# A change to a kernel

A Trainium2 kernel in raw Bass. Each change is traced through the code before it is run; then its result is given, and at the end why.

## The inputs

From the reference program:

~~~python
D_MODEL = 2048
BATCH = 1
SEQ = 512
DEPTH = 1
DEC_BATCH = 8
DEC_SEQ = 1
PAST_LEN = 256
PAGE_SIZE = 128
HEAD_DIM = 64
N_HEADS = 16
D_ATTN = N_HEADS * HEAD_DIM
D_CONV = D_MODEL - D_ATTN
CONV_W = 3
DIL_STEPS = 128
DILATIONS = (1, 4, 16)
WINDOWS = tuple(DIL_STEPS * d for d in DILATIONS)
W_MAX = max(WINDOWS)
N_BUCKETS = 32
MAX_EXACT = N_BUCKETS // 2
MAX_DIST = W_MAX
D_FF = ((8 * D_MODEL + 2) // 3 + 255) // 256 * 256
D_PLE = 256
EPS = 1e-6
SPLITS = [D_ATTN, 2 * D_ATTN, 3 * D_ATTN, 3 * D_ATTN + D_CONV, 3 * D_ATTN + 2 * D_CONV]
D_IN = 3 * D_ATTN + 3 * D_CONV
kernel_name = "hymba_dilated_swa_shortconv_step"
_drawn_inputs = setup_inputs
def setup_inputs(seed: int = 0) -> dict:
    key = jax.random.key(seed)
    ks = jax.random.split(key, 24)
    f32 = jnp.float32
    nrm = lambda k, shape, s=1.0: jax.random.normal(k, shape, f32) * s
    gain = lambda k, shape: 1.0 + 0.05 * jax.random.normal(k, shape, f32)
    L_buf = min(W_MAX, PAST_LEN)
    return {
        "x_prompt": nrm(ks[0], (BATCH, SEQ, D_MODEL)),
        "x_sample": nrm(ks[1], (DEC_BATCH, DEC_SEQ, D_MODEL)),
        "p_prompt": nrm(ks[2], (DEPTH, BATCH, SEQ, D_PLE)),
        "p_sample": nrm(ks[3], (DEPTH, DEC_BATCH, DEC_SEQ, D_PLE)),
        "cache_k": nrm(ks[4], (DEPTH, DEC_BATCH, L_buf, N_HEADS, HEAD_DIM)),
        "cache_v": nrm(ks[5], (DEPTH, DEC_BATCH, L_buf, N_HEADS, HEAD_DIM)),
        "state_conv": nrm(ks[6], (DEPTH, DEC_BATCH, CONV_W - 1, D_CONV)),
        "rel_bias": nrm(ks[7], (N_BUCKETS, N_HEADS), 0.5),
        "g_mix": gain(ks[8], (DEPTH, D_MODEL)),
        "w_in": nrm(ks[9], (DEPTH, D_MODEL, D_IN), D_MODEL ** -0.5),
        "q_norm": gain(ks[10], (DEPTH, HEAD_DIM)),
        "k_norm": gain(ks[11], (DEPTH, HEAD_DIM)),
        "conv_w": nrm(ks[12], (DEPTH, CONV_W, D_CONV), CONV_W ** -0.5),
        "g_attn_out": gain(ks[13], (DEPTH, D_ATTN)),
        "g_conv_out": gain(ks[14], (DEPTH, D_CONV)),
        "w_out": nrm(ks[15], (DEPTH, D_ATTN + D_CONV, D_MODEL), (D_ATTN + D_CONV) ** -0.5),
        "g_ffn": gain(ks[16], (DEPTH, D_MODEL)),
        "w_gate": nrm(ks[17], (DEPTH, D_MODEL, D_FF), D_MODEL ** -0.5),
        "w_up": nrm(ks[18], (DEPTH, D_MODEL, D_FF), D_MODEL ** -0.5),
        "w_down": nrm(ks[19], (DEPTH, D_FF, D_MODEL), D_FF ** -0.5),
        "g_ple": gain(ks[20], (DEPTH, D_MODEL)),
        "w_ple_gate": nrm(ks[21], (DEPTH, D_MODEL, D_MODEL), D_MODEL ** -0.5),
        "w_ple_proj": nrm(ks[22], (DEPTH, D_PLE, D_MODEL), D_PLE ** -0.5),
    }
def setup_inputs(seed=0):
    import zlib
    import numpy as np
    out = dict(_drawn_inputs(seed))
    spreads = {}
    factors = {'g_ple': 21.502}
    for name, (base, spread) in spreads.items():
        noise = np.random.default_rng([zlib.crc32(name.encode()), seed]).standard_normal(out[name].shape)
        drawn = base * np.exp(spread * noise) if base else spread * noise
        out[name] = __import__('jax').numpy.asarray(drawn.astype(out[name].dtype))
    for name, factor in factors.items():
        out[name] = (out[name] * factor).astype(out[name].dtype)
    return out
~~~

## The kernel

This version passes the check below. Parts that the changes do not touch are left out, as marked.

~~~python
from contextlib import ExitStack
import numpy as np
import concourse.bass as bass
from concourse import mybir
F32 = mybir.dt.float32
F32R = mybir.dt.float32r
ALU = mybir.AluOpType
ACT = mybir.ActivationFunctionType
X = mybir.AxisListType.X
P = 128
D_MODEL, SEQ, DEC, PAST = 2048, 512, 8, 256
HEADS, HD = 16, 64
# ... lines 13 to 16 left out
DIL_STEPS, DILATIONS = 128, (1, 4, 16)
EPS = 1e-6
MASKED = -1e30
T = SEQ + DEC
HALF = T // 2
# ... lines 22 to 26 left out
UNIT = KU * P
RAW, HILO = 2, 4
KP2 = KT // 2
EARLY = KP2 // 2
FT = D_FF // P
PAIRS = FT
TURN = 4
# ... lines 34 to 43 left out
U_ATTN = U_CONV + KT
U_G = U_ATTN + KT
# ... lines 46 to 53 left out
T_ATTN = T_CONV + KT
T_D = T_ATTN + KT
T_PLE = T_D + CHUNKS * KT
T_GATE = T_PLE + KT
ROWS = dict(mix=0, ffn=KT, ple=2 * KT, attn=3 * KT, conv=3 * KT + KA, taps=3 * KT + KA + KC)
# ... lines 59 to 66 left out
N_X, N_CONV, N_ATTN, N_FFN, N_PLE = range(1, 6)
CONSTANTS = 13
PIECES = 8
# ... lines 70 to 78 stand in the diff
    large = MAX_EXACT + (np.log(n.astype(np.float32) / MAX_EXACT)
                         / np.float32(np.log(MAX_DIST / MAX_EXACT)) * (BUCKETS - MAX_EXACT)).astype(np.int32)
    bucket = np.where(dist < MAX_EXACT, dist, np.minimum(large, BUCKETS - 1))
    count = sum(((dist >= 0) & (dist % d == 0) & (dist <= d * DIL_STEPS)).astype(int) for d in DILATIONS)
    table = np.zeros((BUCKETS + 1, BIAS_W), np.float32)
    for x in range(BIAS_W):
        if count[x]:
# ... lines 86 to 90 left out
class Span:
    def __init__(self, first, per=0, turn=0):
        assert first % HILO == 0 and per % HILO == 0
        self.first, self.per, self.turn = first, per, turn
    def count(self, u):
        return self.turn * self.per + (self.first + u + 1)
    def landed(self, u):
        first = self.first - G_UNITS if self.first >= U_D else self.first
        return self.turn * (16 * self.per // RAW) + 16 * ((first + u) // RAW + 1)
def build(nc, cache_k, cache_v, state_conv, rel_bias, w_in, w_out, w_down, w_ple_gate, w_gate, w_up,
# ... lines 101 to 108 left out
    def sem(name):
        return ctx.enter_context(nc.semaphore(name))
# ... lines 111 to 113 left out
    whi = sb("whi", [P, HILO, UNIT], F32R)
    wlo = sb("wlo", [P, HILO, UNIT], F32R)
# ... lines 116 to 118 left out
    rstd = sb("rstd", [P, T])
    gsq = sb("gsq", [P, T])
    tmp = sb("tmp", [P, 4, T])
# ... lines 122 to 131 left out
    hid = sb("hid", [P, KT, T], scope=lower)
# ... lines 133 to 175 left out
    t_even = sb("t_even", [P, 4, HALF], scope=gu)
# ... lines 177 to 187 left out
    sig_t = sb("sig_t", [P, 2, T], scope=upper)
    up_t = sb("up_t", [P, 2, T], scope=upper)
# ... lines 190 to 194 left out
    after = ExitStack()
    proj = sb("proj", [P, KT, T], scope=after)
    after.close()
    block_11, block_21, block_12 = (blocks[:, n, :] for n in range(3))
    sum_1, sum_2 = wraw[:, 0, :], wraw[:, 1, :]
    t_odd = tmp[:, 0:2, :].rearrange("p a t -> p (a t)").rearrange("p (n h) -> p n h", h=HALF)
    def halves(tile):
        return tile.rearrange("p (h t) -> p h t", h=2)
    third = (halves(acc_attn), halves(rstd[:, :]))
    def sums_of(p):
        if p == KP2 - 2:
            return [third[0][:, 0, :], third[0][:, 1, :], third[1][:, 0, :], third[1][:, 1, :]]
        return [(t_odd if p % 2 and p < KP2 - 1 else t_even)[:, n, :] for n in range(4)]
    def sum_groups(p):
# ... lines 209 to 215 stand in the diff
    def mixed(t):
        return (slots_c if t < KT // 2 else slots_a)[:, t % (KT // 2), :, :]
# ... lines 218 to 234 left out
    aux = ctx.enter_context(nc.psum_tensor("aux", [P, 4, 512], F32))
    BANK_S, BANK_D, BANK_T, BANK_O = range(4)
    def bank(at):
        return acc[:, at[0], at[1], 0:HALF]
# ... lines 239 to 247 stand in the diff
    aux_sum = (aux.rearrange("p b f -> p (b f)")[:, 0:2 * (1024 - HALF)]
               .rearrange("p (h t) -> p h t", h=2)[:, :, 0:HALF])
    landed = [sem(f"unit_landed{i}") for i in range(RAW)]
    s_whi = sem("weights_hi_written")
    s_wlo = sem("weights_split")
    s_unit = sem("unit_multiplied")
    s_read = sem("product_read")
# ... lines 255 to 287 left out
    s_nsum, s_nroot, s_ninv = sem("norm_summed"), sem("norm_root"), sem("norm_rstd")
    l_res = [sem(f"residual_landed{i}") for i in range(2)]
    s_h = sem("h_tile_summed")
    s_hsq, s_hsum = sem("h_tile_squared"), sem("h_squares_added")
    s_sig, s_f, s_fhi = sem("sigmoid"), sem("hidden_step"), sem("hidden_hi")
    d_h = [sem(f"h_stored{g}") for g in range(4)]
    d_fhi, d_flo = sem("hidden_hi_stored"), [sem(f"hidden_lo_stored{i}") for i in range(2)]
    l_f0 = [sem(f"first_hidden_landed{n}") for n in range(DOWN[0][0])]
    l_f = [[sem(f"hidden_landed{c}_{part}") for part in range(len(DOWN[c]))] for c in range(CHUNKS)]
    l_11, l_21, l_12 = sem("block11_landed"), sem("block21_landed"), sem("block12_landed")
    l_22 = [sem(f"block22_landed{i}") for i in range(2)]
    s_minus = sem("odd_columns_negated")
# ... lines 300 to 307 stand in the diff
    d_last = sem("last_y_stored")
    s_half, s_hscaled, s_hsig, s_hprod, s_hy = (sem("last_half_multiplied"), sem("last_half_scaled"), sem("last_half_sigmoid"),
                                                sem("last_half_times_p"), sem("last_half_added"))
    d_y = sem("y_stored")
    s_freed, s_passed = sem("sync_waits_passed"), sem("pool_waits_passed")
    FIRST = Span(0)
    block = ctx.enter_context(nc.Block())
    @block.sync
    def _(sp):
        def load(at, u, w, k0, nk, tile, width=P):
            if not (at.first + u < RAW):
                sp.wait_ge(s_wlo, at.count(u) - RAW)
                sp.sem_inc(s_freed, 1)
            sp.dma_start(wraw[:, u % RAW, 0:nk * width],
                         w[bass.ds(tile, 1), :, k0 * width:(k0 + nk) * width].squeeze(0)).then_inc(landed[u % RAW], 16)
        def load_x(g):
            sp.dma_start(hid[:, g * XP:(g + 1) * XP, :], x_tiles[:, g * XP:(g + 1) * XP, :]).then_inc(l_x[g], 16)
        def pair(at, j, first=False):
# ... lines 326 to 334 left out
        pair(FIRST, 0, first=True)
# ... lines 336 to 342 left out
        with sp.Fori(0, KT // 4) as i:
# ... lines 344 to 346 left out
        def block(to, w, row, parity, tile, landed_at):
            sp.dma_start(to, w[bass.ds(tile + row, 1), :, parity * UNIT:(parity + 1) * UNIT].squeeze(0)
# ... lines 349 to 366 stand in the diff
                else:
                    block(block_22(0), w_gate, 1, 1, i * 2 + 2, l_22[0])
        sp.wait_ge(s_o, 2 * KA)
        sp.wait_ge(s_out, 4 * KA)
        block_pair(0, first=True)
        with sp.Fori(1, PAIRS // 2 - 1) as i:
            block_pair(i)
        block_pair(PAIRS // 2 - 1, last=True)
# ... lines 375 to 377 left out
        sp.wait_ge(s_wlo, U_D)
        sp.wait_ge(s_sum, 4 * PAIRS)
        sp.wait_ge(d_fhi, 16 * 2)
        sp.wait_ge(d_flo[0], 16)
        sp.wait_ge(d_flo[1], 16)
# ... lines 383 to 385 left out
            load_hidden(0, n)
        for m in range(2, KT):
# ... lines 388 to 394 stand in the diff
                load_hidden(1, m - 5)
            if m == 12:
                sp.wait_ge(d_fhi, 16 * (PAIRS // 2))
                sp.wait_ge(d_flo[0], 16 * (PAIRS // 4))
                sp.wait_ge(d_flo[1], 16 * (PAIRS // 4))
# ... lines 400 to 422 left out
    def _(pe):
        mm = nc.tensor.matmul
        def unit(at, u, operand, tiles, slot, first, last, ready=None, between=None, n0=0, signal=True, to=None):
            pe.wait_ge(s_wlo, at.count(u))
            to = acc_of(slot) if to is None else to
            for n, kt in enumerate(tiles):
# ... lines 429 to 432 left out
                w_h = whi[:, u % HILO, (n0 + n) * P:(n0 + n + 1) * P]
                w_l = wlo[:, u % HILO, (n0 + n) * P:(n0 + n + 1) * P]
                x = operand(kt)
                begin, end = first and n == 0, last and n == len(tiles) - 1
# ... lines 437 to 452 left out
        def products(out, hi, lo, rhi, rlo, begin, end):
            mm(out, hi, rhi, start=begin, stop=False)
            mm(out, hi, rlo, start=False, stop=False)
            return mm(out, lo, rhi, start=False, stop=end)
# ... lines 457 to 580 left out
        at = Span(U_CONV)
# ... lines 582 to 590 left out
        pe.wait_ge(s_ninv, N_CONV)
# ... lines 592 to 596 left out
        for i in range(2, KT):
# ... lines 598 to 602 left out
            else:
                pe.wait_ge(s_read, T_CONV + i - 1)
# ... lines 605 to 610 left out
        with pe.Fori(0, 4) as i:
            at = Span(U_ATTN, 4, i)
# ... lines 613 to 675 stand in the diff
        for r in range(TURN):
            gate_up(Span(U_G), 0, r, fresh=True)
        with pe.Fori(1, PAIRS // TURN) as it:
            for r in range(TURN):
                gate_up(Span(U_G, 7 * TURN, it), it, r)
        def down_units(c, part):
            n0 = sum(DOWN[c][:part])
# ... lines 683 to 691 stand in the diff
            for b in range(4):
                pe.wait_ge(s_read, i * 4 + (T_D + b - 3))
                unit(Span(U_D, 4, i), b, *down_units(0, 0), b % 2, True, True, to=first_down(b))
        for c in range(1, CHUNKS):
            with pe.Fori(0, KT // 2) as i:
                at = Span(U_CHUNK[c], 4, i)
                pe.wait_ge(l_f[c][0], 16 * DOWN[c][0])
                for b in range(2):
                    pe.wait_ge(s_read, i * 2 + (T_D + c * KT + b - 1))
# ... lines 701 to 704 left out
        at = Span(U_PLE)
        for i in range(KT // PT):
            pe.wait_ge(s_wlo, at.count(i))
            for n in range(PT):
# ... lines 709 to 711 left out
                if m >= 2:
                    pe.wait_ge(s_read, T_PLE + m - 3)
# ... lines 714 to 720 stand in the diff
                done.then_inc(s_unit if n == PT - 1 else s_pm, 1)
        pe.wait_ge(s_x, 3 * KT)
        pe.wait_ge(s_sqs, SQ_PLE)
        pe.wait_ge(s_read, T_PLE + KT - 2)
        spread_sum(ones, acc_h).then_inc(s_nsum, 1)
        def gate(i, last_turn=False):
            at = Span(U_GATE, 4, i)
            for b in range(2):
                pe.wait_ge(s_read, i * 2 + (T_GATE + b - 1))
# ... lines 730 to 736 left out
        at = Span(U_GATE + KT * 2 - 4)
        pe.wait_ge(s_wlo, at.count(3))
        for h in range(2):
            out, side = acc_of(1)[:, h, :], slice(h * HALF, (h + 1) * HALF)
            for part in range(2):
                for n in range(KU):
                    w_h = whi[:, (2 + part) % HILO, n * P:(n + 1) * P]
                    w_l = wlo[:, (2 + part) % HILO, n * P:(n + 1) * P]
# ... lines 745 to 749 left out
    def _(act):
        on = nc.scalar.activation
        def split(at, u, width=UNIT):
# ... lines 753 to 825 left out
        def pair(at, j, a, last=False):
# ... lines 827 to 872 left out
        at = Span(U_CONV)
        act.wait_ge(s_conv, KC)
        conv_hi(KC - 1)
        for i in range(KT):
            if i == 0:
                act.wait_ge(s_nsum, N_CONV)
                on(gsq[:, 0:QB], aux[:, BANK_D, 0:QB], ACT.Sqrt, bias=EPS, scale=1.0 / D_CONV)
                on(gsq[0:DEC, QB:QB + 1], aux[0:DEC, BANK_D, QB:QB + 1], ACT.Sqrt, bias=EPS, scale=1.0 / D_CONV
                   ).then_inc(s_nroot, 1)
# ... lines 882 to 892 left out
            if i == KT - 1:
                act.wait_ge(s_nsum, N_ATTN)
                root_of(rstd_attn, D_ATTN).then_inc(s_nroot, 1)
        def block_hi(at, it, r, v):
            w = 7 * r + v
            nn = it * 4 + r
# ... lines 899 to 913 stand in the diff
            act.wait_ge(s_h, KT + 2 * p + 2)
            if p >= 2:
                act.wait_ge(s_parts, 4 * (p - 1))
            g0 = ROWS["ffn"] + 2 * p
            on(b12[:, p % 2, :], hid[:, 2 * p, HALF:T], ACT.Copy, scale=cols[:, g0:g0 + 1]).then_inc(s_b12, 1)
        def even_top_hi(p):
            g0 = ROWS["ffn"] + 2 * p
            return on(part_hi(p, 0, 1).squeeze(1), hid[:, 2 * p, 0:HALF], ACT.Copy, scale=cols[:, g0:g0 + 1])
        def odd_hi(p):
            g1 = ROWS["ffn"] + 2 * p + 1
# ... lines 924 to 929 left out
        def square_h(i):
# ... lines 931 to 933 left out
            on(acc_h if i == 0 else gsq[:, :], hid[:, i, :], ACT.Square).then_inc(s_hsq, 1)
# ... lines 935 to 947 left out
        act.wait_ge(s_unit, U_G)
# ... lines 949 to 952 left out
        half_scaled(KP2 - 1)
        for p in range(EARLY, KP2):
# ... lines 955 to 958 left out
        block_hi(Span(U_G), 0, 0, HILO)
        sums_hi(EARLY + 3)
# ... lines 961 to 986 stand in the diff
                    block_hi(at, it, (w + HILO) // 7, (w + HILO) % 7)
                elif not last:
                    block_hi(at, it, TURN, w + HILO - 7 * TURN)
                else:
                    split(Span(U_D), w + HILO - 7 * TURN, DOWN[0][0] * P)
# ... lines 992 to 1006 stand in the diff
            on(sig_t[:, :, :].bitcast(F32R), source, ACT.Copy).then_inc(s_fhi, 1)
        for r in range(TURN):
            gate_up(Span(U_G), 0, r, fresh=True)
        with act.Fori(1, PAIRS // TURN - 1) as it:
            for r in range(TURN):
                gate_up(Span(U_G, 7 * TURN, it), it, r)
        it = PAIRS // TURN - 1
# ... lines 1014 to 1016 left out
        def first_copy(i, b):
            m = i * 4 + b
            act.wait_ge(s_unit, m + (U_D + 1))
            on(halves(hid[:, m, :]), first_down(b), ACT.Copy).then_inc(s_read, 1)
# ... lines 1021 to 1027 left out
        act.wait_ge(s_f, PAIRS // 2 * 3)
# ... lines 1029 to 1071 left out
    def _(dve):
        V = nc.vector
        def split(at, u, width=UNIT):
# ... lines 1075 to 1077 left out
        def scaled(out, slot, by, source=None):
# ... lines 1079 to 1295 left out
        def pair(at, j, a, last=False):
# ... lines 1297 to 1333 left out
        at = Span(U_CONV)
        for i in range(KT):
# ... lines 1336 to 1349 left out
            scaled(act_t[:, :], i % 2, rstd, spare if i == 2 else None).then_inc(s_read, 1)
            dve.wait_ge(s_read, T_CONV + i + 1)
# ... lines 1352 to 1354 left out
            V.tensor_tensor(hid[:, m, :], act_t[:, :], res[:, i % 2, :], ALU.add).then_inc(s_h, 1)
# ... lines 1356 to 1367 left out
            if i == KT - 1:
                dve.wait_ge(s_nroot, N_ATTN)
                V.reciprocal(rstd_attn[:, :], rstd_attn[:, :]).then_inc(s_ninv, 1)
# ... lines 1371 to 1409 stand in the diff
            dve.wait_ge(s_b12, p + 1)
            dve.wait_ge(s_h, KT + 2 * p + 2)
            g0 = cols[:, ROWS["ffn"] + 2 * p:ROWS["ffn"] + 2 * p + 1]
            g1 = cols[:, ROWS["ffn"] + 2 * p + 1:ROWS["ffn"] + 2 * p + 2]
            to, half, g1_minus = sums_of(p), b12[:, p % 2, :], odd_minus[:, p:p + 1]
            V.scalar_tensor_tensor(to[1], hid[:, 2 * p, 0:HALF], g0, half, ALU.mult, ALU.subtract
                                   ).then_inc(s_parts, 1)
# ... lines 1417 to 1426 stand in the diff
            return V.scalar_tensor_tensor(part_lo(p, 0, 1).squeeze(1), hid[:, 2 * p, 0:HALF], g0,
                                          part_hi(p, 0, 1).squeeze(1).bitcast(F32), ALU.mult, ALU.subtract)
        def odd_lo(p):
            g1 = cols[:, ROWS["ffn"] + 2 * p + 1:ROWS["ffn"] + 2 * p + 2]
            return V.scalar_tensor_tensor(part_lo(p, 1, 3), halves(hid[:, 2 * p + 1, :]), g1,
                                          part_hi(p, 1, 3).bitcast(F32), ALU.mult, ALU.subtract)
# ... lines 1433 to 1437 left out
        def square_added(m):
# ... lines 1439 to 1441 left out
            V.tensor_tensor(acc_h, acc_h, gsq[:, :], ALU.add).then_inc(s_hsum, 1)
        V.tensor_scalar(odd_minus[:, :], cols[:, ROWS["ffn"]:ROWS["ffn"] + KT].rearrange("p (n a) -> p n a", a=2)[:, :, 1],
                        -1.0, None, ALU.mult).then_inc(s_minus, 1)
        dve.wait_ge(s_ninv, N_ATTN)
# ... lines 1446 to 1466 left out
        dve.wait_ge(d_h[0], 16)
# ... lines 1468 to 1474 left out
        dve.wait_ge(d_h[1], 16)
        sums_lo(EARLY)
        sums_lo(EARLY + 1)
        parts_added(KP2 - 1)
        dve.wait_ge(d_h[2], 16)
        dve.wait_ge(s_lo_b, EARLY)
        sums_lo(EARLY + 2)
        sums_lo(EARLY + 3)
# ... lines 1483 to 1488 stand in the diff
            V.tensor_tensor(gate_set, gate_set, up_t[:, :, :], ALU.mult).then_inc(s_f, 1)
        def hidden_lo(i, gate_set):
            dve.wait_ge(s_fhi, i + 1)
# ... lines 1492 to 1532 stand in the diff
                    blocks_ahead(at, it, (w + HILO) // 7, (w + HILO) % 7)
                elif not last:
# ... lines 1535 to 1545 stand in the diff
            for r in range(TURN):
                gate_up(Span(U_G, 7 * TURN, it), it, r)
# ... lines 1548 to 1553 stand in the diff
            for b in range(4):
                split(Span(U_D, 4, i), HILO + b, DOWN[0][0] * P)
        for b in range(4):
            split(Span(U_CHUNK[1] - 4), HILO + b)
        for c in range(1, CHUNKS):
# ... lines 1559 to 1563 left out
            def down_pair(c, i, final=False):
# ... lines 1565 to 1567 left out
                for b in range(2):
                    m = i * 2 + b
                    dve.wait_ge(s_unit, at.count(2 + b))
                    if c == 2:
                        dve.wait_ge(s_h, m + (2 * KT + 1))
                    else:
                        dve.wait_ge(s_read, m + (T_D + (c - 1) * KT + 1))
                    V.tensor_tensor(halves(hid[:, m, :]), acc_of(b), halves(hid[:, m, :]), ALU.add).then_inc(s_read, 1)
                    split(at, HILO + 2 + b)
                    if c == 1:
                        dve.wait_ge(s_read, m + (T_D + KT + 1))
                        dve.wait_ge(l_res[b], i * 16 + (16 * (KT // 2) + 16))
                        V.tensor_tensor(hid[:, m, :], res[:, b, :], hid[:, m, :], ALU.add).then_inc(s_h, 1)
                    if c == CHUNKS - 1 and not final:
                        ple_lo(m)
            def ple_lo(m):
                slot = slots_b[:, bass.ds(m + 1, 1), :, :].squeeze(1)
                dve.wait_ge(s_xhi, m + (2 * KT + 1))
                V.scalar_tensor_tensor(slot[:, 1, :], hid[:, m, :], cols[:, bass.ds(m + ROWS["ple"], 1)],
                                       slot[:, 0, :].bitcast(F32), ALU.mult, ALU.subtract).then_inc(s_x, 1)
# ... lines 1588 to 1590 left out
            else:
                with dve.Fori(0, KT // 2 - 1) as i:
                    down_pair(c, i)
                down_pair(c, KT // 2 - 1, final=True)
        for u in range(KT // PT):
            for n in range(PT):
                if n == PT - 1:
                    dve.wait_ge(s_unit, U_PLE + u + 1)
# ... lines 1599 to 1605 stand in the diff
                    ple_lo(KT - 3 + m)
        split(Span(U_PLE), KT // PT - 1 + HILO)
        dve.wait_ge(s_nroot, N_PLE)
        V.reciprocal(rstd[:, :], rstd[:, :]).then_inc(s_ninv, 1)
        dve.wait_ge(s_ninv, N_PLE)
        def gate(i, first_turn=False, last_turn=False):
            at = Span(U_GATE, 4, i)
            for b in range(2):
# ... lines 1614 to 1616 left out
                if last_turn and b == 1:
                    dve.wait_ge(s_y, m * 2)
                    for h in range(2):
                        side = slice(h * HALF, (h + 1) * HALF)
                        dve.wait_ge(s_half, h + 1)
                        V.tensor_tensor(res[:, 0, side], acc_of(1)[:, h, :], rstd[:, side], ALU.mult).then_inc(s_hscaled, 1)
                        dve.wait_ge(s_hsig, h + 1)
                        V.tensor_tensor(res[:, 1, side], proj[:, m, side], act_t[:, side], ALU.mult).then_inc(s_hprod, 1)
                        dve.wait_ge(s_hprod, h + 1)
                        V.tensor_tensor(hid[:, m, side], res[:, 1, side], hid[:, m, side], ALU.add).then_inc(s_hy, 1)
# ... lines 1627 to 1642 left out
    def _(pool):
        G = nc.gpsimd
# ... lines 1645 to 1663 left out
        def attention(a, fresh=False):
# ... lines 1665 to 1698 left out
        G.affine_select(out=ident[:, :], in_=ident[:, :], compare_op=ALU.not_equal, fill=1.0, base=0,
                        pattern=[[-1, P]], channel_multiplier=1).then_inc(s_const, 1)
# ... lines 1701 to 1729 left out
        def pair(a, fresh=False):
# ... lines 1731 to 1734 left out
        pair(0, fresh=True)
# ... lines 1736 to 1753 left out
        for m in range(KT):
            pool.wait_ge(s_h, m + (KT + 1))
            if m % 4 == 3:
                pool.dma_start(h_dram[:, m - 3:m + 1, :], hid[:, m - 3:m + 1, :]).then_inc(d_h[m // 4], 16)
        def store_hidden(i, s):
            pool.wait_ge(s_f, i * 3 + 3)
            apart()
            pool.dma_start(f_dram[:, bass.ds(i * 2, 2), 0, :], sig_t[:, :, :]).then_inc(d_fhi, 16)
            pool.dma_start(f_dram[:, bass.ds(i * 2, 2), 1, :], tmp[:, 2 * s:2 * s + 2, :]
# ... lines 1763 to 1783 stand in the diff
        for m in range(2, KT):
            pool.wait_ge(s_h, 2 * KT + m - 1)
            load_residual(m)
        pool.wait_ge(s_h, 3 * KT)
        pool.wait_ge(d_flo[1], 16 * (PAIRS // 4))
        pool.dma_start(p_t, p_tiles).then_inc(l_p, 16)
        G.memset(acc_h, 0.0).then_inc(s_zero, 1)
        pool.wait_ge(s_zero, 1)
        with pool.Fori(0, KT) as m:
            pool.wait_ge(s_read, m + (T_PLE - KT + 1))
# ... lines 1794 to 1845 left out
~~~

## The check

Each version is built for the chip and then run in the instruction-level simulator with its race detector on. The run must end, and the outputs must be finite and agree with the reference within bounds. A version can fail by a data race, a semaphore race, a deadlock, NaN or inf, wrong values, a read of memory that it has not written, or a refusal by the build. The simulator fills memory that was never written with NaN and refuses most reads of bytes that still belong to an earlier tile. The race detector takes semaphore waits and drains, with what follows from them, as order. Queue order serves between TensorE's matmuls and transposes, except in the row-tile case below; on another engine it does not order a compute instruction's write after an earlier compute instruction's read, whatever the distance. It also counts as data races, when nothing orders them, two engines on one PSUM bank and 32-partition quadrant, reads included; two matmuls from different row tiles of one tiling mode into one bank and quadrant; and two Pool instructions in which different Q7 cores both read or both write the same 16 partitions, the cores being counted from each operand's start partition. A wait on an engine's compute instruction covers its earlier compute instructions. Most reads of SBUF or PSUM bytes last written under another tensor's name are refused, padding included.

## Change 1, to the kernel above

~~~diff
--- before.py
+++ after.py
@@ -70,9 +70,8 @@
 XP = KT // PIECES
 START_SPLITS = (1, 8)
 X_SQUARES = (range(0, 4), range(4, 8), range(8, 12), range(12, KT))
-X_OF = (0, 3, 1, 4, 5, 6, 2)
-Z_, X_, Y_, W_ = (0, 0), (0, 1), (1, 0), (1, 1)
-BANK_OF = (Z_, X_, Z_, Y_, W_, X_, Y_)
+X_OF = (0, 1, 3, 6, 4, 5, 2)
+STARTS = (0, 1, 3)
 def bucket_table():
     dist = SEQ - 1 - np.arange(BIAS_W)
     n = np.maximum(dist, 1)
@@ -209,7 +208,7 @@
         if p == KP2 - 2:
             return [(3, 5, third[0]), (5, 7, third[1])]
         return [(3, 7, (t_odd if p % 2 and p < KP2 - 1 else t_even)[:, :, :])]
-    q1_t, v2_t, v3_t, v25_t = (t_even[:, n, :] for n in range(4))
+    q0_t, v2_t, p5_t = (t_even[:, n, :] for n in range(3))
     p_t = tmp[:, 0:2, :]
     def block_22(n):
         return blocks[:, 3 + n % 2, :]
@@ -239,9 +238,17 @@
     def pair_of(tile):
         return tile.rearrange("p n (h t) -> p n h t", h=2)
     def first_down(m):
+        return (spare_low, acc_of(0), spare, acc_of(1))[m]
+    def first_ple(m):
         return (spare, spare_low, acc_of(0), acc_of(1))[m]
-    def first_to(u):
-        return aux[:, BANK_T, 0:HALF] if u == 2 else bank(BANK_OF[u])
+    def banks_of(parity, first=False):
+        if first:
+            z, z1, w, x = bank((0, 0)), bank((0, 1)), aux[:, BANK_T, 0:HALF], bank((1, 0))
+        elif parity == 0:
+            z, z1, w, x = bank((0, 0)), bank((0, 0)), bank((1, 1)), bank((0, 1))
+        else:
+            z, z1, w, x = aux[:, BANK_T, 0:HALF], aux[:, BANK_T, 0:HALF], bank((1, 0)), aux[:, BANK_O, 0:HALF]
+        return z, w, z1, x, z1, x, z1
     def acc_of(slot):
         return acc[:, slot, :, 0:HALF]
     spare, spare_low = aux[:, BANK_T:BANK_O + 1, 0:HALF], aux[:, BANK_S:BANK_D + 1, 0:HALF]
@@ -300,8 +307,10 @@
     s_hi_a, s_hi_b = sem("late_hi_even_top"), sem("late_hi_odd")
     s_lo_a, s_lo_b = sem("late_split_even_top"), sem("late_split_odd")
     s_b12, s_parts, s_xphi, s_xp = (sem("half_scaled"), sem("parts_added"), sem("parts_hi"), sem("parts_split"))
-    s_sum, s_cp, s_ev, s_c11, s_sc = (sem("blocks_added"), sem("products_copied"), sem("products_combined"),
-                                      sem("corner_combined"), sem("pair_scaled"))
+    s_sum, s_sc = sem("blocks_added"), sem("pair_scaled")
+    s_q0, s_v2c, s_p5 = sem("product_0_kept"), sem("products_01_kept"), sem("product_5_kept")
+    s_11, s_1b, s_1a, s_0b = (sem("top_left_out"), sem("bottom_right_out"), sem("bottom_left_out"),
+                              sem("top_right_out"))
     l_p, s_phi, s_p2 = sem("p_landed"), sem("p_hi"), sem("p_split")
     s_pm = sem("p_tile_multiplied")
     s_y = sem("y_step")
@@ -349,18 +358,26 @@
                          ).then_inc(landed_at, 16)
         def block_pair(i, first=False, last=False):
             for e, w in enumerate((w_gate, w_up)):
-                if not (first and e == 0):
+                fresh = first and e == 0
+                if not fresh:
+                    sp.wait_ge(s_sum, i * 8 + (4 * e - 3))
+                    sp.sem_inc(s_freed, 1)
+                block(block_11, w, 0, 0, i * 2, l_11)
+                if fresh:
+                    block(block_21, w, 1, 0, i * 2, l_21)
+                    block(block_22(0), w, 1, 1, i * 2, l_22[0])
+                else:
+                    sp.wait_ge(s_sum, i * 8 + (4 * e - 1))
+                    sp.sem_inc(s_freed, 1)
+                block(block_12, w, 0, 1, i * 2, l_12)
+                if not fresh:
                     sp.wait_ge(s_sum, i * 8 + 4 * e)
                     sp.sem_inc(s_freed, 1)
-                block(block_11, w, 0, 0, i * 2, l_11)
-                block(block_21, w, 1, 0, i * 2, l_21)
-                if first and e == 0:
-                    block(block_22(0), w, 1, 1, i * 2, l_22[0])
-                block(block_12, w, 0, 1, i * 2, l_12)
+                    block(block_21, w, 1, 0, i * 2, l_21)
                 if last and e == 1:
                     continue
-                if not (first and e == 0):
-                    sp.wait_ge(s_wlo, i * 14 + (U_G + 7 * e - 7 + 5))
+                if not fresh:
+                    sp.wait_ge(s_wlo, i * 14 + (U_G + 7 * e - 1))
                     sp.sem_inc(s_freed, 1)
                 if e == 0:
                     block(block_22(1), w_up, 1, 1, i * 2, l_22[1])
@@ -388,7 +405,9 @@
             load(Span(U_D), m, w_down, 0, DOWN[0][0], m)
             if m == 4:
                 sp.wait_ge(s_unit, U_D)
-                sp.wait_ge(s_ev, 6 * PAIRS)
+                sp.wait_ge(s_11, PAIRS)
+                sp.wait_ge(s_1b, PAIRS)
+                sp.wait_ge(s_1a, PAIRS)
                 sp.wait_ge(d_flo[0], 16 * 5)
                 sp.wait_ge(d_flo[1], 16 * 4)
             if m >= 5:
@@ -613,63 +632,73 @@
             for b in range(4):
                 pe.wait_ge(s_read, i * 4 + (T_ATTN + b - 1))
                 unit(at, b, mixed, range(KC, KT), b % 2, True, True, (s_x, KT + KC + 1) if b == 0 else None)
-        def triple(to, w, u, p):
+        def triple(to, w, u, p, begin):
             w_h = whi[:, w % HILO, p * P:(p + 1) * P]
             w_l = wlo[:, w % HILO, p * P:(p + 1) * P]
             n = X_OF[u]
             hi, lo = part_hi(p, n, n + 1).squeeze(1), part_lo(p, n, n + 1).squeeze(1)
-            mm(to, w_h, hi, start=p == 0, stop=False)
-            mm(to, w_h, lo, start=False, stop=False)
-            return mm(to, w_l, hi, start=False, stop=p == KP2 - 1)
-        def triples(w, u, pairs):
-            for p in pairs:
-                done = triple(bank(BANK_OF[u]), w, u, p)
-            return done
+            mm(to, w_h, hi, start=begin and p == 0, stop=False, skip_group_check=not begin)
+            mm(to, w_h, lo, start=False, stop=False, skip_group_check=not begin)
+            return mm(to, w_l, hi, start=False, stop=p == KP2 - 1, skip_group_check=not begin)
         def first_products(at):
+            to = banks_of(0, True)
             for u in range(4):
                 pe.wait_ge(s_wlo, at.count(u))
-                if u in (0, 3):
-                    pe.wait_ge(s_read, T_D - 1 + u // 3)
-                if u == 2:
+                if u == 0:
+                    pe.wait_ge(s_read, T_D - 1)
+                if u == 1:
                     pe.wait_ge(s_pt2, 8 * KA)
+                if u == 3:
+                    pe.wait_ge(s_read, T_D)
                 for p in range(EARLY):
                     pe.wait_ge(s_xp, p + 1)
-                    triple(first_to(u), u, u, p)
+                    triple(to[u], u, u, p, True)
             for p in range(EARLY, KP2):
                 pe.wait_ge(s_lo_a, p - EARLY + 1)
-                done = triple(first_to(0), 0, 0, p)
+                done = triple(to[0], 0, 0, p, True)
             done.then_inc(s_unit, 1)
             for p in range(EARLY, KP2 - 1):
                 pe.wait_ge(s_lo_b, p - EARLY + 1)
-                triple(first_to(2), 2, 2, p)
+                triple(to[1], 1, 1, p, True)
             for p in range(EARLY, KP2):
                 pe.wait_ge(s_xp, p + 1)
-                done = triple(first_to(1), 1, 1, p)
+                if p == KP2 - 1:
+                    triple(to[1], 1, 1, p, True).then_inc(s_unit, 1)
+                done = triple(to[2], 2, 2, p, True)
                 if p == KP2 - 1:
                     done.then_inc(s_unit, 1)
-                    triple(first_to(2), 2, 2, p).then_inc(s_unit, 1)
-                done = triple(first_to(3), 3, 3, p)
+                done = triple(to[3], 3, 3, p, True)
             done.then_inc(s_unit, 1)
         def gate_up(at, it, r, fresh=False):
             first = fresh and r == 0
+            n = it * TURN + r
+            to = banks_of(r % 2, first)
             if first:
                 first_products(at)
             for u in range(4 if first else 0, 7):
                 w = 7 * r + u
                 pe.wait_ge(s_wlo, at.count(w))
-                if u == 0:
-                    pe.wait_ge(s_cp, it * 8 + 2 * r)
-                if u == 1:
-                    pe.wait_ge(s_ev, it * 24 + (6 * r - 2))
+                if u == 0 and not (fresh and r < 2):
+                    pe.wait_ge(s_0b, n - 1)
+                if u == 0 and fresh and r == 1:
+                    pe.wait_ge(s_11, 1)
+                if u == 1 and not (fresh and r < 2):
+                    pe.wait_ge(s_11, n - 1)
+                if u == 1 and fresh and r == 1:
+                    pe.wait_ge(s_1a, 1)
                 if u == 2:
-                    pe.wait_ge(s_cp, it * 8 + (2 * r + 1))
-                if u == 3:
-                    pe.wait_ge(s_ev, it * 24 + 6 * r)
+                    pe.wait_ge(s_q0, n + 1)
+                if u == 3 and not (fresh and r < 2):
+                    pe.wait_ge(s_1a, n - 1)
+                if u == 4:
+                    pe.wait_ge(s_v2c, n + 1)
                 if u == 5:
-                    pe.wait_ge(s_ev, it * 24 + (6 * r + 1))
+                    pe.wait_ge(s_p5, n + 1)
                 if u == 6:
-                    pe.wait_ge(s_ev, it * 24 + (6 * r + 2))
-                triples(w, u, range(KP2)).then_inc(s_unit, 1)
+                    pe.wait_ge(s_1b, n + 1)
+                for p in range(KP2):
+                    done = triple(to[u], w, u, p, u in STARTS or first and u == 2)
+                done.then_inc(s_unit, 1)
                 if first and u == 4:
                     pe.wait_ge(s_hsum, KT - 1)
                     spread_sum(ones, acc_h).then_inc(s_nsum, 1)
@@ -683,9 +712,13 @@
             return lambda n: f_slot(c, n), range(n0, n0 + DOWN[c][part])
         pe.wait_ge(s_nroot, N_FFN)
         for b in range(4):
-            if b >= 2:
-                pe.wait_ge(s_cp, 2 * PAIRS)
-                pe.wait_ge(s_ev, 6 * PAIRS)
+            if b == 1:
+                pe.wait_ge(s_0b, PAIRS - 1)
+                pe.wait_ge(s_1a, PAIRS - 1)
+            if b == 2:
+                pe.wait_ge(s_0b, PAIRS)
+                pe.wait_ge(s_1a, PAIRS)
+                pe.wait_ge(s_11, PAIRS)
             unit(Span(U_D), b, *down_units(0, 0), b % 2, True, True,
                  between=(lambda n: pe.wait_ge(l_f0[n], 16)) if b == 0 else None, to=first_down(b))
         with pe.Fori(1, KT // 4) as i:
@@ -714,7 +747,7 @@
                 for kt in range(KP):
                     at_n = slice((kt * PT + n) * P, (kt * PT + n + 1) * P)
                     for h in range(2):
-                        done = products(first_down(m % 4)[:, h, :], whi[:, i % HILO, at_n], wlo[:, i % HILO, at_n],
+                        done = products(first_ple(m % 4)[:, h, :], whi[:, i % HILO, at_n], wlo[:, i % HILO, at_n],
                                         p_slot(kt)[:, 0, h * HALF:(h + 1) * HALF],
                                         p_slot(kt)[:, 1, h * HALF:(h + 1) * HALF],
                                         kt == 0, kt == KP - 1)
@@ -899,15 +932,15 @@
             if v == 0:
                 act.wait_ge(l_11, nn * 16 + 16)
                 source = block_11
-            elif v == 2:
+            elif v == 1:
                 act.wait_ge(l_12, nn * 16 + 16)
                 source = block_12
-            elif v == 4:
+            elif v == 5:
                 act.wait_ge(l_22[r % 2], it * 32 + (r // 2 * 16 + 16))
                 source = block_22(r)
             else:
-                act.wait_ge(s_sum, it * 16 + (4 * r + {1: 2, 3: 1, 5: 4, 6: 3}[v]))
-                source = sum_2 if v in (1, 6) else sum_1
+                act.wait_ge(s_sum, it * 16 + (4 * r + {2: 2, 3: 1, 4: 4, 6: 3}[v]))
+                source = sum_2 if v in (2, 6) else sum_1
             act.wait_ge(s_unit, at.count(w) - HILO)
             on(whi[:, w % HILO, :], source, ACT.Copy).then_inc(s_whi, 1)
         def half_scaled(p):
@@ -961,26 +994,30 @@
         square_h(KT - 1)
         def gate_up(at, it, r, fresh=False, last=False):
             i = it * 2 + r // 2
+            n = it * TURN + r
             gate_set = tmp[:, r // 2 * 2:r // 2 * 2 + 2, :]
             first = fresh and r == 0
+            tile = gate_set if r % 2 == 0 else up_t[:, :, :]
+            to = banks_of(r % 2, first)
             for u in range(7):
                 w = 7 * r + u
-                act.wait_ge(s_unit, at.count(w))
+                if u in (0, 2, 3, 6) and not (first and u > 0):
+                    act.wait_ge(s_unit, at.count(w))
                 if u == 0:
                     if not first:
-                        act.wait_ge(s_ev, it * 24 + (6 * r - 5))
-                        act.wait_ge(s_c11, it * 4 + r)
-                    on(q1_t, bank(Z_), ACT.Copy).then_inc(s_cp, 1)
-                if u == 2:
-                    if r % 2 == 0:
-                        if not fresh:
-                            act.wait_ge(d_flo[r // 2], it * 16)
-                        to = gate_set[:, 0, 0:HALF]
-                    else:
-                        if not (fresh and r == 1):
-                            act.wait_ge(s_f, i * 3 - 1)
-                        to = up_t[:, 0, 0:HALF]
-                    on(to, first_to(2) if first else bank(Z_), ACT.Copy).then_inc(s_cp, 1)
+                        act.wait_ge(s_11, n)
+                    if fresh and r == 1:
+                        act.wait_ge(s_0b, 1)
+                    on(q0_t, to[0], ACT.Copy).then_inc(s_q0, 1)
+                if u == 2 and not first:
+                    act.wait_ge(s_1a, n)
+                    on(v2_t, to[2], ACT.Copy).then_inc(s_v2c, 1)
+                if u == 3 and not first:
+                    act.wait_ge(s_1b, n)
+                    on(p5_t, to[3], ACT.Copy).then_inc(s_p5, 1)
+                if u == 6 and not first:
+                    act.wait_ge(s_11, n + 1)
+                    on(tile[:, 0, HALF:T], to[6], ACT.Copy).then_inc(s_0b, 1)
                 if first and u == 0:
                     pass
                 elif w + HILO < 7 * TURN:
@@ -992,15 +1029,15 @@
                 if first and u == 4:
                     act.wait_ge(s_nsum, N_FFN)
                     root_of(rstd, D_MODEL).then_inc(s_nroot, 1)
-                if r % 2 == 1 and u == 0:
-                    act.wait_ge(s_sc, it * 4 + r)
+                if r % 2 == 1 and u == 2:
+                    act.wait_ge(s_sc, n)
                     if fresh and r == 1:
                         act.wait_ge(d_h[3], 16)
                     else:
                         act.wait_ge(s_f, i * 3)
                         act.wait_ge(d_fhi, i * 16)
                     on(sig_t[:, :, :], gate_set, ACT.Sigmoid).then_inc(s_sig, 1)
-                if r % 2 == 0 and u == 1 and not first:
+                if r % 2 == 0 and u == 2 and not first:
                     hidden_hi(it * 2 + r // 2 - 1, tmp[:, (r // 2 + 1) % 2 * 2:(r // 2 + 1) % 2 * 2 + 2, :])
         def hidden_hi(i, source):
             act.wait_ge(s_f, i * 3 + 2)
@@ -1371,39 +1408,37 @@
         def block_sum(at, it, r, n):
             nn = it * 4 + r
             if n == 1:
+                dve.wait_ge(l_11, nn * 16 + 16)
                 dve.wait_ge(l_21, nn * 16 + 16)
+                dve.wait_ge(s_wlo, at.count(7 * r - 1))
+                out, a, b = sum_1, block_11, block_21
+            if n == 2:
                 dve.wait_ge(l_22[r % 2], it * 32 + (r // 2 * 16 + 16))
-                dve.wait_ge(s_wlo, at.count(7 * r - 2))
-                out, a, b = sum_1, block_21, block_22(r)
-            if n == 2:
-                dve.wait_ge(l_11, nn * 16 + 16)
-                dve.wait_ge(s_wlo, at.count(7 * r - 1))
                 dve.wait_ge(s_sum, it * 16 + (4 * r + 1))
-                out, a, b = sum_2, sum_1, block_11
+                out, a, b = sum_2, sum_1, block_22(r)
             if n == 3:
                 dve.wait_ge(l_12, nn * 16 + 16)
+                dve.wait_ge(s_wlo, at.count(7 * r + 2))
                 dve.wait_ge(s_sum, it * 16 + (4 * r + 2))
-                dve.wait_ge(s_wlo, at.count(7 * r + 1))
                 out, a, b = sum_2, sum_2, block_12
             if n == 4:
                 dve.wait_ge(s_wlo, at.count(7 * r + 3))
-                out, a, b = sum_1, block_11, block_21
+                out, a, b = sum_1, block_21, block_22(r)
             V.tensor_tensor(out, a, b, ALU.add).then_inc(s_sum, 1)
         def block_lo(at, r, v):
             w = 7 * r + v
-            source = (block_11, sum_2, block_12, sum_1, block_22(r), sum_1, sum_2)[v]
+            source = (block_11, block_12, sum_2, sum_1, sum_1, block_22(r), sum_2)[v]
             dve.wait_ge(s_whi, at.count(w))
             V.tensor_tensor(wlo[:, w % HILO, :], source, whi[:, w % HILO, :].bitcast(F32), ALU.subtract
                             ).then_inc(s_wlo, 1)
         def blocks_ahead(at, it, r, v):
-            if v == 0:
+            if v == 1:
                 block_sum(at, it, r, 1)
                 block_sum(at, it, r, 2)
-            if v == 2:
+            block_lo(at, r, v)
+            if v == 3:
                 block_sum(at, it, r, 3)
-            if v == 4:
                 block_sum(at, it, r, 4)
-            block_lo(at, r, v)
         def parts_added(p):
             if p >= 2 and p != 6:
                 dve.wait_ge(s_xp, p - 1 if p < 6 else 5)
@@ -1417,10 +1452,10 @@
             V.scalar_tensor_tensor(to[3], hid[:, 2 * p + 1, HALF:T], g1_minus, half, ALU.mult, ALU.add
                                    ).then_inc(s_parts, 1)
             dve.wait_ge(s_parts, 4 * p + 1)
-            V.scalar_tensor_tensor(to[0], hid[:, 2 * p + 1, HALF:T], g1, to[1], ALU.mult, ALU.add
+            V.scalar_tensor_tensor(to[0], hid[:, 2 * p + 1, HALF:T], g1_minus, to[1], ALU.mult, ALU.subtract
                                    ).then_inc(s_parts, 1)
             dve.wait_ge(s_parts, 4 * p + 3)
-            V.scalar_tensor_tensor(to[2], hid[:, 2 * p + 1, 0:HALF], g1, to[0], ALU.mult, ALU.subtract
+            V.scalar_tensor_tensor(to[2], hid[:, 2 * p + 1, 0:HALF], g1, to[0], ALU.mult, ALU.add
                                    ).then_inc(s_parts, 1)
         def even_top_lo(p):
             g0 = cols[:, ROWS["ffn"] + 2 * p:ROWS["ffn"] + 2 * p + 1]
@@ -1483,6 +1518,10 @@
         blocks_ahead(Span(U_G), 0, 0, HILO)
         square_added(KT - 2)
         square_added(KT - 1)
+        def pair_scaled(n, tile):
+            dve.wait_ge(s_0b, n + 1)
+            dve.wait_ge(s_1a, n + 1)
+            V.tensor_tensor(tile, tile, rstd[:, :].unsqueeze(1).broadcast_to([P, 2, T]), ALU.mult).then_inc(s_sc, 1)
         def hidden_last(i, gate_set):
             dve.wait_ge(s_sc, i * 2 + 2)
             dve.wait_ge(s_f, i * 3 + 1)
@@ -1492,41 +1531,49 @@
             V.tensor_tensor(gate_set.bitcast(F32R), gate_set, sig_t[:, :, :], ALU.subtract).then_inc(s_f, 1)
         def gate_up(at, it, r, fresh=False, last=False):
             i = it * 2 + r // 2
+            n = it * TURN + r
             gate_set = tmp[:, r // 2 * 2:r // 2 * 2 + 2, :]
             set_before = tmp[:, (r // 2 + 1) % 2 * 2:(r // 2 + 1) % 2 * 2 + 2, :]
             tile = gate_set if r % 2 == 0 else up_t[:, :, :]
             first = fresh and r == 0
+            to = banks_of(r % 2, first)
             for u in range(7):
                 w = 7 * r + u
-                if u in (1, 3, 5, 6):
+                if u in (1, 4, 5) or first and u in (2, 3, 6):
                     dve.wait_ge(s_unit, at.count(w))
+                if u == 0 and r % 2 == 0 and not first:
+                    pair_scaled(n - 1, up_t[:, :, :])
                 if u == 1:
-                    dve.wait_ge(s_cp, it * 8 + (2 * r + 1))
-                    if not first:
-                        dve.wait_ge(s_ev, it * 24 + 6 * r)
-                    V.tensor_tensor(v2_t, bank(X_), q1_t, ALU.subtract).then_inc(s_ev, 1)
-                if u == 3:
-                    dve.wait_ge(s_ev, it * 24 + (6 * r + 1))
-                    V.tensor_tensor(v25_t, v2_t, bank(Y_), ALU.subtract).then_inc(s_ev, 1)
+                    dve.wait_ge(s_q0, n + 1)
+                    if r % 2 == 0 and not fresh:
+                        dve.wait_ge(d_flo[r // 2], it * 16)
+                    if r % 2 == 1 and not (fresh and r == 1):
+                        dve.wait_ge(s_f, i * 3 - 1)
+                    V.tensor_tensor(tile[:, 0, 0:HALF], to[1], q0_t, ALU.add).then_inc(s_11, 1)
+                    if r % 2 == 1:
+                        pair_scaled(n - 1, gate_set)
+                    elif not first:
+                        hidden_last(it * 2 + r // 2 - 1, set_before)
+                if first and u == 2:
+                    V.tensor_tensor(v2_t, to[2], q0_t, ALU.add).then_inc(s_v2c, 1)
+                if first and u == 3:
+                    V.tensor_tensor(p5_t, to[3], q0_t, ALU.subtract).then_inc(s_p5, 1)
+                if u == 3 and r % 2 == 1:
+                    dve.wait_ge(s_sig, i + 1)
+                    V.tensor_tensor(gate_set, gate_set, sig_t[:, :, :], ALU.mult).then_inc(s_f, 1)
+                if u == 3 and r % 2 == 0 and not first:
+                    hidden_lo(it * 2 + r // 2 - 1, set_before)
+                if u == 4:
+                    dve.wait_ge(s_p5, n + 1)
+                    V.tensor_tensor(tile[:, 1, HALF:T], p5_t, to[4], ALU.subtract).then_inc(s_1b, 1)
                 if u == 5:
-                    V.tensor_tensor(v3_t, bank(X_), v2_t, ALU.add).then_inc(s_ev, 1)
-                    dve.wait_ge(s_cp, it * 8 + (2 * r + 2))
-                    dve.wait_ge(s_ev, it * 24 + (6 * r + 2))
-                    V.tensor_tensor(tile[:, 1, HALF:T], bank(X_), v25_t, ALU.add).then_inc(s_ev, 1)
-                    dve.wait_ge(s_ev, it * 24 + (6 * r + 3))
-                    V.tensor_tensor(tile[:, 1, 0:HALF], bank(W_), v3_t, ALU.add).then_inc(s_ev, 1)
-                if u == 6:
-                    V.tensor_tensor(tile[:, 0, HALF:T], bank(Y_), v25_t, ALU.subtract).then_inc(s_ev, 1)
-                    if first:
-                        dve.wait_ge(s_nroot, N_FFN)
-                        V.reciprocal(rstd[:, :], rstd[:, :]).then_inc(s_ninv, 1)
-                        dve.wait_ge(s_ninv, N_FFN)
-                    dve.wait_ge(s_ev, it * 24 + (6 * r + 6))
-                    dve.wait_ge(s_c11, it * 4 + (r + 1))
-                    V.tensor_tensor(tile, tile, rstd[:, :].unsqueeze(1).broadcast_to([P, 2, T]), ALU.mult
-                                    ).then_inc(s_sc, 1)
-                if r % 2 == 0 and u == 0 and not first:
-                    hidden_last(it * 2 + r // 2 - 1, set_before)
+                    dve.wait_ge(s_v2c, n + 1)
+                    V.tensor_tensor(tile[:, 1, 0:HALF], to[5], v2_t, ALU.subtract).then_inc(s_1a, 1)
+                if first and u == 6:
+                    V.tensor_tensor(tile[:, 0, HALF:T], to[6], q0_t, ALU.add).then_inc(s_0b, 1)
+                    dve.wait_ge(s_nroot, N_FFN)
+                    V.reciprocal(rstd[:, :], rstd[:, :]).then_inc(s_ninv, 1)
+                    dve.wait_ge(s_ninv, N_FFN)
                 if first and u == 0:
                     pass
                 elif w + HILO < 7 * TURN:
@@ -1535,11 +1582,6 @@
                     blocks_ahead(at, it, TURN, w + HILO - 7 * TURN)
                 else:
                     split(Span(U_D), w + HILO - 7 * TURN, DOWN[0][0] * P)
-                if r % 2 == 1 and u == 1:
-                    dve.wait_ge(s_sig, i + 1)
-                    V.tensor_tensor(gate_set, gate_set, sig_t[:, :, :], ALU.mult).then_inc(s_f, 1)
-                if r % 2 == 0 and u == 2 and not first:
-                    hidden_lo(it * 2 + r // 2 - 1, set_before)
         for r in range(TURN):
             gate_up(Span(U_G), 0, r, fresh=True)
         with dve.Fori(1, PAIRS // TURN - 1) as it:
@@ -1548,6 +1590,7 @@
         it = PAIRS // TURN - 1
         for r in range(TURN):
             gate_up(Span(U_G + 7 * TURN * it), it, r, last=r == TURN - 1)
+        pair_scaled(PAIRS - 1, up_t[:, :, :])
         hidden_last(PAIRS // 2 - 1, tmp[:, 2:4, :])
         hidden_lo(PAIRS // 2 - 1, tmp[:, 2:4, :])
         with dve.Fori(0, KT // 4 - 1) as i:
@@ -1599,7 +1642,7 @@
                 else:
                     dve.wait_ge(s_pm, u * (PT - 1) + n + 1)
                 m = u * PT + n
-                V.tensor_copy(halves(proj[:, m, :]), first_down(m % 4)).then_inc(s_read, 1)
+                V.tensor_copy(halves(proj[:, m, :]), first_ple(m % 4)).then_inc(s_read, 1)
                 if n == 1 and u > 0:
                     split(Span(U_PLE), u - 1 + HILO)
                 if m in (1, 2):
@@ -1763,21 +1806,11 @@
                            ).then_inc(d_flo[s], 16)
         def load_residual(m):
             pool.dma_start(res[:, m % 2, :], h_dram[:, m, :]).then_inc(l_res[m % 2], 16)
-        def corner(it, r):
-            tile = tmp[:, r // 2 * 2, 0:HALF] if r % 2 == 0 else up_t[:, 0, 0:HALF]
-            pool.wait_ge(s_cp, it * 8 + (2 * r + 2))
-            G.tensor_tensor(tile, tile, q1_t, ALU.add).then_inc(s_c11, 1)
-        def corners(it, fresh=False):
-            for r in range(TURN):
-                corner(it, r)
-                if r % 2 == 0 and not (fresh and r == 0):
-                    store_hidden(it * 2 + (r // 2 - 1), (r // 2 + 1) % 2)
-        corners(0, fresh=True)
-        with pool.Fori(1, PAIRS // TURN) as it:
-            corners(it)
+        with pool.Fori(0, PAIRS // TURN) as it:
+            for half in range(2):
+                store_hidden(it * 2 + half, half)
         for g in range(4):
             pool.wait_ge(d_h[g], 16)
-        store_hidden(PAIRS // 2 - 1, 1)
         pool.wait_ge(d_flo[0], 16 * (PAIRS // 4))
         load_residual(0)
         load_residual(1)
~~~

### Trace

1. Hunks in order.
 - `X_OF`, `STARTS`: new operand per product; `BANK_OF` dropped.
 - `t_even` becomes `q0_t, v2_t, p5_t`.
 - `first_down` reordered, `first_ple` keeps the old order, `banks_of` gives PSUM banks by parity.
 - `s_cp`, `s_ev`, `s_c11` give way to seven semaphores.
 - Sync: block loads 11, 12, 21, 22 wait separately; `load_hidden(1, ..)` has new waits.
 - PE: `triple` accumulates across products; `first_products`, `gate_up` and the down entry have new waits.
 - ACT: `block_hi` sources; copies `q0`, `v2`, `p5` and the top-right output.
 - DVE: sums, signs in `parts_added`, outputs, `pair_scaled` postponed.
 - Pool: `corner` removed, stores in one loop.

2. Algebra. Let Et, Eb, Ot, Ob be the halves of the even and odd tiles. Then `to[1]`=Et-Eb, `to[3]`=Eb-Ob, `to[0]`=-Ob-`to[1]`=Eb-Ob-Et, `to[2]`=Ot+`to[0]`. Parts 0, 1, 2 are Et, Ot, Ob and parts 3..6 are `to[0..3]`. Weights by `block_lo`: a11, a12, a11+a21+a22, a11+a21, a21+a22, a22, a11+a21+a22+a12. With `X_OF`: P0=a11·Et, P1=a12·Ot, P2=(a11+a21+a22)(Eb-Ob-Et), P3=(a11+a21)(Eb-Ob), P4=(a21+a22)(Et-Eb), P5=a22(Ot-Ob-Et+Eb), P6=(all)·Ob.

3. Outputs on an ordinary turn. Bank z holds P0, P0+P2, +P4, +P6 in turn; x holds P3, then P3+P5. Top left P0+P1 is right. Bottom right P3-(P0+P2+P4): Eb gives a21, Ob gives a22, Et cancels. Bottom left P3+P5-(P0+P2): Et gives a21, Ot gives a22, the rest cancels. Top right P0+P2+P4+P6: Eb gives a11, Ob gives a12. All four hold.

4. First turn: z1 is a separate bank, so P0 is absent from it. `v2_t = to[2] + q0_t`, `p5_t = to[3] - q0_t`, and `to[6] + q0_t` put it back, each exactly once. Correct.

5. Do the accumulating products meet set written bits? `start=begin and p == 0` with `u in STARTS or first and u == 2`. P2 on an ordinary turn, P4, P5 and P6 have no start flag. The Trainium skill's PSUM page says a matmul without `first_mm` adds where the bit is set. The bits were set by P0 or P3 in that same bank, and no other start lands there meanwhile: z, w and x are three banks. `spread_sum` goes to columns 0..259 and 764..1023 of `aux`, if `aux_sum` is its target, which are banks S and D. The first turn uses 00, 01, T and 10. `skip_group_check` is a builder argument; its definition is not printed.

6. Bank reuse. Parity 0: z 00, w 11, x 01. Parity 1: z T, w 10, x O. At n=4, z is reused from n=2: `s_0b >= 3`, n=2's last read. For w, `s_11 >= 3`; for x, `s_1a >= 3`. For r=1, T held the first w: `s_11, 1`. Bank 10 held the first x, last read for the bottom left: `s_1a, 1`. At r=2, bank 01 held the first z1, last read by the top right: `s_0b >= 1` at u=0. Bank O at r=1 was last the last head pair's attention output, whose reads come before DVE's `s_read` reaches `T_D`.

7. Reads of partial banks. P2 waits for `s_q0 >= n+1`, P4 for `s_v2c`, P5 for `s_p5`, P6 for `s_1b`. Each is the increment of the instruction that reads the bank about to be added to, so PE and reader never share one.

8. Staging tiles. ACT overwrites `q0_t` after `s_11 >= n`; its reader is the top-left add. For r=1 the first turn's extra readers end with `s_0b`, and `act.wait_ge(s_0b, 1)` is there. `v2_t` has `s_1a >= n`, `p5_t` has `s_1b >= n`. Against the old parts in `t_even`, the first `q0_t` write follows `square_h(KT - 1)`, whose waits are in unseen lines; the address and the moment of this write are those of `q1_t` before.

9. Could two engines raising one semaphore race? DVE raises `s_0b`, `s_v2c`, `s_p5` once for n=0, ACT later. ACT at r=1 has waited for `s_0b` 1 before its own 0b; its v2 copy waited for `s_1a` 1 and its p5 copy for `s_1b` 1, both after the DVE increments. Ordered.

10. Weight sums. `block_sum` 1 waits `count(7r-1)`, so the old v=4 and v=6 readers are done. Sum 2 waits for sum 1. Sum 3 replaces `sum_2` after `count(7r+2)`, sum 4 replaces `sum_1` after `count(7r+3)`. ACT's map {2:2, 3:1, 4:4, 6:3} agrees. ACT's reads precede the lo by `s_whi`.

11. Loads. For nn=2i+e, block_11 waits for 4(nn-1)+1, the previous sum 1, which is its last reader, after lo 0. Block_12 waits for the previous sum 3, block_21 for sum 4, block_22 for lo 5 of nn-1 (`U_G+7nn-1`). With r=TURN, `l_22[0]` is asked for it*32+48, the next trip's gate block. Consistent. `s_freed` gains increments; no printed line waits on it.

12. Output tiles. An even turn writes the set after `d_flo[r // 2] >= it*16`; an odd one writes `up_t` after `s_f >= 3i-1`, the previous `hidden_last`. ACT's top-right write waits for `s_11 >= n+1`, hence inherits both. `pair_scaled(n-1)` waits for `s_0b >= n` and `s_1a >= n`; top left comes through ACT's `s_11`, bottom right through PE's `s_1b` before P6. So the DVE read after write does not rest on queue order.

13. Hang? Odd turn: DVE u=1 scales the gate after ACT's u=6 of the turn before; ACT's sigmoid at u=2 waits `s_sc >= n`; DVE multiplies at u=3. ACT's block at u=2 (v=6) needs sum 3, made at DVE u=6 of the turn before. Even turn: DVE u=0 scales, u=1 `hidden_last`; ACT u=2 `hidden_hi`; DVE u=3 `hidden_lo`. ACT at u=5 wants sum 2 of the next turn, made at DVE u=4, which needs p5 from ACT u=3. At u=4 of the first turn, ACT issues the block before its `s_nsum` wait, and DVE asks for `s_nroot` at u=6 only. No cycle appears.

14. Start: units 0 and 1 take parts 0 and 1, guarded by `s_lo_a`, `s_lo_b` and finally `s_xp` KP2; units 2 and 3 by `s_xp`. Increments come in order 0, 1, 2, 3. The calls for v=0..3 ahead of it are unseen.

15. End: PAIRS=44. b=0 takes S and D after `s_nroot`; b=1 banks 00, 01 of n=42 after `s_0b` and `s_1a` 43; b=2 T, O after 44; b=3 after `s_11` 44. Chunk 1 reuses slot 0 after `T_D+KT-1`, past its reader m=13. Sync's `s_11`, `s_1b`, `s_1a` cover every reader of `t_even`. Pool stores 11·2=22 pairs, with s=i%2.

16. Operands: each new add has at most one PSUM input, and every output is fp32 in SBUF. Semaphores grow by four; the total cannot be formed.

17. No fault follows from the printed lines. The riskiest new access is PE adding P2 into z while ACT may still copy P0; `pe.wait_ge(s_q0, n + 1)` closes it. The remaining doubt is in the unseen start-up calls and the group check. The forecast is a pass.

Verdict before the run: it passes the check (chance of passing: 83 in 100).

### Result

The version failed with a data race.

~~~text
RaceCondition: Single-core race (core 0)
WRITE(up_t) without proper synchronization with prior op READ(hid) that updates h_stored3 to 16, but this WRITE only waited on h_stored3 >= 0. The prior op is SDMA packets on SWDGE queue 0 (qPoolDynamic) engines 0,1,2,3,4,5,6,7,8,9,10,11,12,13,14,15 (#89 on engine 0).
Prior Instruction I-10968 :  PL DMACopy wait:S[h_tile_summed]>=32 out=[dt.float32@h_dram_set+6240:[[8320, 128], [1, 2080]]] in=[dt.float32@hid_set+6240:[[8320, 128], [1, 2080]]] queue=qPoolDynamic mode=Copy oob_is_err=True cce_op=AluOpType.bypass single_packet=False ant_dge_precooked=False  update:S[h_stored3]+=16
Current Instruction I-9661 : DVE TensorTensor wait:S[product_0_kept]>=2 out=[dt.float32@up_t_set:[[1040, 128], [1, 260]]] in=[dt.float32@acc_set+1024:[[2048, 128], [1, 260]], dt.float32@t_even_set:[[1040, 128], [1, 260]]] op=AluOpType.add  update:S[top_left_out]++1
~~~

## Trying a fix

The message's current instruction is DVE's top-left add: it waits for `product_0_kept>=2`, so n=1, and writes 260 columns of `up_t`. The prior one is Pool's store of `hid` tiles 12 to 15 (2080 elements at 6240), whose bytes `up_t` reuses. Pool's `h_tile_summed>=32` only starts that store; `h_stored3` reaching 16 ends it. DVE had waited for it only to 0. Before the change, ACT waited for `d_h[3]` at u=0 and made the first `up_t` write at u=2. The change gives that write to DVE at u=1 and moves ACT's sigmoid, with its wait, to u=2, while `s_f` is skipped for the fresh odd turn. DVE needs the wait before this add. ACT's wait still guards `sig_t`; the later `up_t` writes follow either wait.

~~~diff
--- before.py
+++ after.py
@@ -1548,4 +1548,6 @@
                     if r % 2 == 0 and not fresh:
                         dve.wait_ge(d_flo[r // 2], it * 16)
+                    if fresh and r == 1:
+                        dve.wait_ge(d_h[3], 16)
                     if r % 2 == 1 and not (fresh and r == 1):
                         dve.wait_ge(s_f, i * 3 - 1)
~~~

The wait puts every packet of the last `hid` store before DVE's first write of `up_t`, and DVE's earlier waits name `d_h[0]` to `d_h[2]`. Pool's store needs only `s_h`, which is complete by then, so no cycle arises and no semaphore is added. ACT's own earlier reads of `hid` are covered by `s_q0`. What remains is a second fault that the stop hid, in later turns or left-out lines; a pass is likely. Chance of passing: 84 in 100.

The patched version passed the check.

The run confirms that the one wait orders the store before the `up_t` writes; the patched version was not run on a chip. The patch cures the fault and leaves the change whole. It gives up the overlap of the last `hid` store with DVE's work from this add on. The cause lists the sigmoid's move, but in its old place too ACT's wait followed the `q0_t` copy that releases DVE.

## Why change 1 failed

The Trainium skill's DMA page gives the rule: a DMA's completion semaphore is the ordering available, here for a write after the DMA's read. Before the change, DVE's `up_t` writes inherited ACT's wait through `s_cp`.

On a chip a late store would put products into `h_dram`, which `load_residual` reads back. With the long first turn between them, corruption is possible rather than certain; not run.

The trace in hindsight. Step 12 went wrong. It states that an odd turn writes `up_t` after `s_f >= 3i-1`, but the line reads `if r % 2 == 1 and not (fresh and r == 1):`, so at n = 1 there is no such wait. Its "inherits both" therefore hands nothing to ACT's top-right write on that turn; ACT is safe there by its own `d_h[3]` wait.

The trace ran a general odd turn and never asked who used the bytes of `up_t` before its first write. The removed ACT lines, `to = up_t[:, 0, 0:HALF]` on the engine holding that wait, and the DVE's waits ending at `d_h[2]` pointed to the gap. The placement of `up_t` on bytes of `hid` is in left-out lines; the message shows it. Step 17's forecast of a pass and its list of remaining doubts missed the fault too. Step 5 is loose for the first turn, though not the cause: there the written bits under P4 and P6 are those that P2 set in `z1`, not those of P0 or P3. The bank, weight and end counts of steps 6, 10, 11 and 15 stand on recount.

To carry over. When the first write of an overlaid tile moves to another engine, or a DMA-completion wait moves later in its old engine's queue, check on every trip, an exempted first one included, that each write of the overlaid bytes still follows the DMA's completion, by its own engine's wait or through another engine's.
